# A change to a kernel

A Trainium2 kernel in raw Bass. Each change is traced through the code before it is run; then its result is given, and at the end why.

## The inputs

From the reference program:

~~~python
D_MODEL = 1024
BATCH = 1
SEQ = 512
DEPTH = 2
CHUNK = 64
N_MIXERS = 2
S5_GROUP = 16
S5_GROUPS = D_MODEL // S5_GROUP
S5_STATE = 64
S5_DT_MIN = 0.001
S5_DT_MAX = 0.1
S5_LAMBDA_RE_MAX = -1e-4
DA_HEADS = 8
DA_HEAD_DIM = D_MODEL // DA_HEADS // 2
DA_V_DIM = 2 * DA_HEAD_DIM
ROPE_THETA = 10000.0
Q_BLOCK = 128
MAX_POS_OFFSET = 65536
D_FF = 2816
CONV_WIDTH = 3
EPS = 1e-6
N_S5 = (DEPTH + 1) // 2
N_DA = DEPTH // 2
kernel_name = "hybrid_s5_diffattn_convffn_block"
~~~

The reference program's inputs, by name, type and shape:

~~~text
x: float32 [1, 512, 1024]
c: float32 [1, 1024]
positions: int32 [1, 512]
ada_w: float32 [2, 1024, 6144]
ada_b: float32 [2, 6144]
norm_g: float32 [2, 4, 1024]
s5_a_re: float32 [1, 64, 64]
s5_a_im: float32 [1, 64, 64]
s5_log_dt: float32 [1, 64]
s5_b_re: float32 [1, 64, 64, 16]
s5_b_im: float32 [1, 64, 64, 16]
s5_c_re: float32 [1, 64, 16, 64]
s5_c_im: float32 [1, 64, 16, 64]
s5_d: float32 [1, 1024]
s5_w_glu: float32 [1, 1024, 2048]
da_w_qkv: float32 [1, 1024, 3072]
da_w_o: float32 [1, 1024, 1024]
da_lq1: float32 [1, 64]
da_lk1: float32 [1, 64]
da_lq2: float32 [1, 64]
da_lk2: float32 [1, 64]
da_subln_g: float32 [1, 128]
ffn_w_in: float32 [2, 1024, 5632]
ffn_conv_w: float32 [2, 3, 5632]
ffn_conv_b: float32 [2, 5632]
ffn_w_out: float32 [2, 2816, 1024]
~~~

## The kernel

This version passes the check below. Parts that the changes do not touch are left out, as marked.

~~~python
import itertools
import math
from contextlib import ExitStack
from functools import partial
import numpy as np
import concourse.bass as bass
from concourse import mybir
F32 = mybir.dt.float32
F32R = mybir.dt.float32r
I32 = mybir.dt.int32
ALU = mybir.AluOpType
ACT = mybir.ActivationFunctionType
AXX = mybir.AxisListType.X
P = 128
D = 1024
SEQ = 512
KT = D // P
UNIT = 2048
# ... lines 19 to 21 left out
CG = 16
GROUPS = D // CG
PAIRS = GROUPS // 2
BL = 8
NB = SEQ // BL
OCTS = 4
PO = PAIRS // OCTS
LAM_MAX = -1e-4
HEADS = 8
HD = 64
# ... lines 32 to 40 left out
U_QK = U_V + N_V
# ... lines 42 to 48 stand in the diff
PI_A = 6.28125
PI_B = float(np.float32(round((TWO_PI - PI_A) * 2.0 ** 19) / 2.0 ** 19))
# ... lines 51 to 55 left out
def build(nc, a, out_t):
    ctx = ExitStack()
    with ctx:
        base = [nc.sbuf_base]
        def at(name, shape, dt, offset):
            return nc.alloc_sbuf_tensor_at(name, shape, dt, offset=offset)
# ... lines 62 to 65 left out
        def sb(name, shape, dt=F32):
            n = int(np.prod(shape[1:])) * 4
            return at(name, shape, dt, place(n))
        def sem(name):
            return ctx.enter_context(nc.semaphore(name))
        raw_at = place(2 * UNIT * 4)
# ... lines 72 to 77 left out
        h_at = place(2 * KT * SEQ * 4)
# ... lines 79 to 86 left out
        ada_ring = at("ada_ring", [P, 2, UNIT], F32, big_at + (JT - 8) * SEQ * 4)
        ada_acc = at("ada_acc", [P, 2, UNIT], F32, big_at + (2 * JT - 8) * SEQ * 4)
# ... lines 89 to 95 stand in the diff
        rot_s = at("rot_s", [P, PAIRS, NB], F32, x_at + PAIRS * NB * 4)
        lb_re = at("lb_re", [P, PAIRS, BL, CG], F32, h_at)
        lb_im = at("lb_im", [P, PAIRS, BL, CG], F32, h_at + PAIRS * BL * CG * 4)
        o = big_at
# ... lines 100 to 113 stand in the diff
        v_re = at("v_re", [P, PO * NB], F32, o); o += PO * NB * 4
        v_ni = at("v_ni", [P, PO * NB], F32, o); o += PO * NB * 4
        bc_par = at("bc_par", [P, 4, PAIRS, CG], F32, o)
# ... lines 117 to 123 stand in the diff
        blk16 = at("blk16", [P, KT, CG], F32, o); o += P * 4
# ... lines 125 to 140 left out
        ca = sb("ca", [P, 2, SEQ])
        cb = sb("cb", [P, 2, SEQ])
        sq = sb("sq", [P, 2, SEQ])
        ssum = sb("ssum", [P, SEQ])
# ... lines 145 to 147 left out
        s5s = at("s5s", [P, 32, PAIRS], F32, s5_at)
        diag = at("diag", [P, QT, P], F32, s5_at)
        on = at("on", [P, QT, P], F32, s5_at + SEQ * 4)
        ident = sb("ident", [P, P])
        ones = sb("ones", [P, P])
        modt = sb("modt", [P, 2, 48])
        ada_b = sb("ada_b", [P, 2, 48])
        norm_g = sb("norm_g", [P, 2, 4, KT])
        pre_a = sb("pre_a", [P, 4, KT])
# ... lines 157 to 163 stand in the diff
        gmask = sb("gmask", [P, BL])
        sub_g = sb("sub_g", [P, 1])
# ... lines 166 to 175 stand in the diff
                                               sem("x_in"), sem("bc_in"))
        pos_in, lam_in = sem("pos_in"), sem("lam_in")
        out_stored = sem("out_stored")
        dve_step, act_step, pool_step = sem("dve_step"), sem("act_step"), sem("pool_step")
        sel_ready = sem("sel_ready")
        ident_ready, const_ready, cond_ready = (sem("ident_ready"), sem("const_ready"),
# ... lines 182 to 202 stand in the diff
        y_tile, sqa_ready, yg_ready, sqc_ready = (sem("y_tile"), sem("sqa_ready"), sem("yg_ready"),
# ... lines 204 to 232 left out
        rot_init, rot_first, rot_copy = sem("rot_init"), sem("rot_first"), sem("rot_copy")
# ... lines 234 to 238 left out
        def wait(eng, s, n):
            if isinstance(n, int) and n <= 0:
                return
            eng.wait_ge(s, n)
# ... lines 243 to 246 left out
        def y5_bank(piece):
            return 4 if piece % 2 else 6
# ... lines 249 to 251 left out
        def wait_x(eng, r, f):
# ... lines 253 to 256 left out
            else:
# ... lines 258 to 267 stand in the diff
            if r == 2:
# ... lines 269 to 275 left out
                eng.wait_ge(y_tile, 5 * (r - 1) + 3 * (f // 4) + f % 4 + 1)
# ... lines 277 to 314 stand in the diff
            for piece in range(2, OCTS):
                load_toeplitz(piece)
            sp.wait_ge(hx_re, OCTS)
            sp.wait_ge(hx_im, OCTS)
            sp.dma_start(x[:], a["x_t"].rearrange("(t p) s -> p t s", p=P)).then_inc(x_in, 16)
            def load_unit(n, s, half):
                sp.wait_ge(split_lo, n - 1)
                sp.dma_start(raw[:, s, :], a["units"][n]).then_inc(raw_landed[s], 16)
            def load_ada(m, s):
                wait(sp, ada_added, m - 1)
                sp.dma_start(ada_ring[:, s, :], a["ada_w"][m + N_ADA_PE]).then_inc(ada_landed[s], 16)
# ... lines 326 to 364 left out
        def _(pool):
            steps = [0]
            def link(ins):
                steps[0] += 1
                ins.then_inc(pool_step, 1)
                pool.wait_ge(pool_step, steps[0])
# ... lines 371 to 373 left out
            nc.gpsimd.memset(ones[:], 1.0).then_inc(const_ready, 1)
# ... lines 375 to 389 stand in the diff
                return v.unsqueeze(2).broadcast_to([P, PAIRS, CG])
            n_rows = {}
            def complex_rows(dr, di, pr, pi, vr, vi, done):
                nc.gpsimd.tensor_tensor(dr, pr, vr, ALU.mult).then_inc(pool_step, 1)
                nc.gpsimd.tensor_tensor(ta, pi, vi, ALU.mult).then_inc(pool_step, 1)
                nc.gpsimd.tensor_tensor(di, pr, vi, ALU.mult).then_inc(pool_step, 1)
                steps[0] += 3
                link(nc.gpsimd.tensor_tensor(tb, pi, vr, ALU.mult))
                nc.gpsimd.tensor_tensor(dr, dr, ta, ALU.subtract).then_inc(done, 1)
# ... lines 399 to 407 stand in the diff
            while m < NB:
# ... lines 409 to 414 left out
                if n > 0:
# ... lines 416 to 419 left out
                    link(nc.gpsimd.tensor_tensor(t, is_, em_c, ALU.mult))
# ... lines 421 to 439 stand in the diff
                link(nc.gpsimd.tensor_copy(dst, s5s[:, 18, g].unsqueeze(2).broadcast_to([P, PO, NB])))
                nc.gpsimd.memset(dst[:, :, 0], 0.0).then_inc(decay_ready, 1)
# ... lines 442 to 445 left out
            def ffn_low(layer, lo=0, hi=JT):
                def body(j, s, half):
                    pool.wait_ge(gelu_done, j + (layer * JT + 1))
                    pool.wait_ge(conv_done, 2 * j + (2 * layer * JT + 2))
                    nc.gpsimd.tensor_tensor(ca[:, s, :], ca[:, s, :], cb[:, s, :], ALU.mult).then_inc(g_ready, 1)
# ... lines 451 to 501 left out
        def _(act):
            A = nc.scalar.activation
            for i, (dst, name) in enumerate(((cond[:, 0, :], "c_cols"), (ada_b[:], "ada_b"),
# ... lines 505 to 507 left out
                act.dma_start(dst, a[name]).then_inc(small_in, 16)
            act.wait_ge(par_in, 16)
            A(s5s[:, 3, :], s5s[:, 2, :], ACT.Tanh, scale=1.0 / 16).then_inc(tanh_ready, 1)
            act.wait_ge(small_in, 16 * 7)
            A(cond[:, 1, :], cond[:, 0, :], ACT.Silu).then_inc(cond_ready, 1)
            act.wait_ge(tanh_arg, 1)
# ... lines 514 to 549 stand in the diff
                for g in range(2 * PO * piece, 2 * PO * (piece + 1)):
# ... lines 551 to 562 stand in the diff
                    act.wait_ge(unit_done, n - 1)
                A(whi[:, s, :], raw[:, s, :], ACT.Copy).then_inc(split_hi, 1)
            def z_steps(piece):
                act.wait_ge(y5_psum, piece + 1)
                wait(act, zt_psum, piece)
# ... lines 568 to 571 left out
            def zt_steps(piece):
                for b in range(2):
                    act.wait_ge(zt_psum, piece + 1)
                    for g2 in range(2):
                        dst = hhi[:, 2 * piece + g2, :].rearrange("p (b t) -> p t b", t=BL)
                        src = psum[:, 2 + b, :].rearrange("p (t g b) -> p g t b", t=4, g=2)
                        ins = A(dst[:, 4 * b:4 * b + 4, :], src[:, g2], ACT.Copy)
# ... lines 579 to 584 stand in the diff
                    split_high(piece, piece, 0)
            def x_square(f):
                act.wait_ge(x_in, 16)
                wait(act, xsq_added, f - 2 if f > 2 else 0)
                A(x_sq[:, f % 2, :] if f else x_sum[:], x[:, f, :], ACT.Square).then_inc(xsq_ready, 1)
            def glu_squares(f):
                y, g = y_glu[:, f, :], gate[:, 0, f:f + 1]
                act.wait_ge(y_ready, f + 1)
                wait(act, sum_a, f - 2 if f > 2 else 0)
                A(sq[:, f % 2, :] if f else ssum[:], y, ACT.Square).then_inc(sqa_ready, 1)
# ... lines 595 to 791 left out
        def _(dve):
            steps = [0]
            TT, TS, STT = nc.vector.tensor_tensor, nc.vector.tensor_scalar, nc.vector.scalar_tensor_tensor
            def count(ins):
                steps[0] += 1
                return ins.then_inc(dve_step, 1)
            def here():
                dve.wait_ge(dve_step, steps[0])
            def link(ins):
                count(ins)
                here()
            def signal(s):
                here()
                dve.sem_inc(s, 1)
            def rsqrt(dst, src, scale, lk, op=ALU.mult):
                w = dst.shape[1]
                v, t = nwt[:, 0, 0:w], nwt[:, 1, 0:w]
                lk(TS(v, src, scale, EPS, op, ALU.add))
                lk(TS(t.bitcast(I32), v.bitcast(I32), 1, None, ALU.logical_shift_right))
                lk(TS(dst.bitcast(I32), t.bitcast(I32), -1.0, RSQRT_MAGIC, ALU.mult, ALU.add))
                for i in range(3):
                    lk(TT(t, dst, dst, ALU.mult))
                    lk(STT(t, t, -0.5, v, ALU.mult, ALU.mult))
                    lk(STT(dst, t, 1.5, dst, ALU.add, ALU.mult))
            def reduced(dst_sin, dst_cos, ang, t, lk):
                lk(TS(t, ang, 1.0 / TWO_PI, ROUND, ALU.mult, ALU.add))
                lk(TS(t, t, -ROUND, None, ALU.add))
                lk(STT(dst_sin, t, -PI_A, ang, ALU.mult, ALU.add))
                lk(STT(dst_sin, t, -PI_B, dst_sin, ALU.mult, ALU.add))
                lk(STT(dst_sin, t, -PI_C, dst_sin, ALU.mult, ALU.add))
                lk(TS(dst_sin, dst_sin, PI_CLAMP, -PI_CLAMP, ALU.min, ALU.max))
                lk(STT(dst_cos, dst_sin, -1.0, dst_sin, ALU.mult, ALU.max))
                lk(TS(dst_cos, dst_cos, -1.0, math.pi / 2, ALU.mult, ALU.add))
            dve.wait_ge(ident_ready, 1)
# ... lines 826 to 839 stand in the diff
                link(nc.vector.reciprocal(t1, t0))
# ... lines 841 to 846 left out
            link(TS(lam_re, a_re, LAM_MAX, None, ALU.min))
# ... lines 848 to 855 stand in the diff
            exp_from_tanh(mag, S[8])
            link(TT(S[18], mag, mag, ALU.mult))
            link(TT(S[18], S[18], S[18], ALU.mult))
            link(TT(S[18], S[18], S[18], ALU.mult))
# ... lines 860 to 869 stand in the diff
                def over(v):
                    return v.broadcast_to([P, m, PAIRS])
                qr, qi = over(pw_re[:, m:m + 1, :]), over(pw_im[:, m:m + 1, :])
                pr, pi = pw_re[:, 1:1 + m, :], pw_im[:, 1:1 + m, :]
                nr, ni = pw_re[:, m + 1:2 * m + 1, :], pw_im[:, m + 1:2 * m + 1, :]
                ta, tb = s5s[:, 20:20 + m, :], s5s[:, 24:24 + m, :]
# ... lines 876 to 894 left out
            link(TT(f_im, f_im, t0, ALU.mult))
# ... lines 896 to 927 stand in the diff
                    link(TT(modt[:, layer, c], psum[:, 7, 48 * layer + KT * ch:48 * layer + KT * ch + KT],
                            ada_b[:, layer, c], ALU.add))
                for ch in chunks:
                    sub, kind = ch // 3, ch % 3
                    c = slice(KT * ch, KT * ch + KT)
                    if kind == 1:
                        link(STT(pre_a[:, 2 * layer + sub, :], modt[:, layer, c], 1.0,
                                 norm_g[:, layer, 2 * sub, :], ALU.add, ALU.mult))
# ... lines 936 to 970 stand in the diff
            W = PO * NB
            def flat(v):
                return v.rearrange("p g b -> p (g b)")
            def split_low(n, s, half):
                dve.wait_ge(split_hi, n + 1)
                TT(wlo[:, s, :], raw[:, s, :], whi[:, s, :].bitcast(F32), ALU.subtract).then_inc(split_lo, 1)
            def zt_low(piece):
                for b in range(2):
                    dve.wait_ge(zt_hi, 2 * piece + b + 1)
                    for g2 in range(2):
                        src = psum[:, 2 + b, :].rearrange("p (t g b) -> p g t b", t=4, g=2)[:, g2]
                        dst = hlo[:, 2 * piece + g2, :].rearrange("p (b t) -> p t b", t=BL)
# ... lines 983 to 1160 left out
            def second_half_low(layer):
                c = slice(UNIT // 2, UNIT)
                dve.wait_ge(split_hi, U_FIN[layer] + 2)
                TT(wlo[:, 1, c], raw[:, 1, c], whi[:, 1, c].bitcast(F32),
                   ALU.subtract).then_inc(split_lo, 1)
            def glu(i, s):
                dve.wait_ge(sig_ready, i + 1)
                TT(y_glu[:, i, :], psum[:, 2 * s, :], ca[:, s, :], ALU.mult).then_inc(y_ready, 1)
                if i < N_GLU - 1:
                    split_low(i + 2, s, None)
                    if i < KT // 2:
                        if i:
# ... lines 1173 to 1178 stand in the diff
            first_half_low(0)
# ... lines 1180 to 1323 left out
        def _(pe):
# ... lines 1325 to 1384 stand in the diff
                wait(pe, in_read, piece)
                for i, inb in enumerate((inb_re, inb_im)):
                    for j in range(PO):
                        for g2 in range(2):
                            gp = PO * piece + j
                            ins = M(psum[64 * g2:64 * g2 + 64, i, NB * j:NB * j + NB],
                                    inb[:, gp, 64 * g2:64 * g2 + 64], u[:, 2 * gp + g2, :],
                                    start=True, stop=True)
                ins.then_inc(in_psum, 1)
# ... lines 1394 to 1396 left out
            def local(piece):
# ... lines 1398 to 1410 stand in the diff
                for i, (cl, landed) in enumerate(((cl_re, hx_re), (cl_im, hx_im))):
                    pe.wait_ge(landed, piece + 1)
                    for j in range(PO):
                        for g2 in range(2):
                            rows = slice(64 * g2, 64 * g2 + 64)
                            ins = M(out_of(piece, j, g2), hx[piece % 2][rows, i, j, 0:NB],
                                    cl[rows, PO * piece + j, 1:, :].rearrange("p k c -> p (k c)"),
                                    start=False, stop=(i == 1), skip_group_check=True)
# ... lines 1419 to 1452 stand in the diff
                w = slice(P * step, P * step + P)
# ... lines 1454 to 1474 left out
            pe.wait_ge(split_lo, 1)
# ... lines 1476 to 1481 stand in the diff
            pe.wait_ge(xsq_added, KT - 1)
# ... lines 1483 to 1744 left out
    rows = w.reshape(2, KT, P, 3, UNIT)
    first = rows[0].transpose(2, 0, 1, 3).reshape(3 * KT, P, UNIT)
    one, two, three = rows[1].transpose(2, 0, 1, 3)
    both = np.stack([two[4:], three[:4]], axis=1).reshape(KT, P, UNIT)
    return np.concatenate([first, one, two[:4], both, three[4:]])
def _cols(v):
    return v.reshape(-1, P).T
def _layout(inp):
# ... lines 1753 to 1761 left out
    return {
# ... lines 1763 to 1765 left out
        "s5_bc": np.stack([state(inp["s5_b_re"][0]), state(inp["s5_b_im"][0]),
# ... lines 1767 to 1773 stand in the diff
        "sub_g": inp["da_subln_g"][0][:, None],
        "rope_c": np.stack([np.tile(inv, P // half), sign], axis=1),
# ... lines 1776 to 1784 left out
    inp = {k: np.asarray(v) for k, v in inputs.items()}
# ... lines 1786 to 1793 left out
~~~

## The check

Each version is built for the chip and then run in the instruction-level simulator with its race detector on. The run must end, and the outputs must be finite and agree with the reference within bounds. A version can fail by a data race, a semaphore race, a deadlock, NaN or inf, wrong values, a read of memory that it has not written, or a refusal by the build. The simulator fills memory that was never written with NaN and refuses most reads of bytes that still belong to an earlier tile.

## Change 1, to the kernel above

~~~diff
--- before.py
+++ after.py
@@ -42,7 +42,7 @@
 U_WO = U_QK + N_QK
 N_UNITS = U_FOUT[1] + N_FOUT
 N_ADA_PE = 3 * KT
-N_ADA0 = 5
+ADA0_SLOT = (0, 1, 2, 3, 4, 0, 1, 2, 3, 4, 0, 1, 0, 1, 0, 5, 6, 1, 0, 5, 6, 1, 0, 5)
 THIRD = UNIT // P
 FOUT_K = 4
 TWO_PI = 2.0 * math.pi
@@ -89,7 +89,9 @@
         glu_sq = at("glu_sq", [P, 2, SEQ], F32, big_at + KT * SEQ * 4)
         x_sq = at("x_sq", [P, 2, SEQ], F32, big_at + (KT + 2) * SEQ * 4)
         x_sum = at("x_sum", [P, SEQ], F32, big_at + (KT + 4) * SEQ * 4)
-        ada0_raw = at("ada0_raw", [P, N_ADA0, UNIT], F32, raw_at)
+        ada0_raw = [at(f"ada0_raw{i}", [P, UNIT], F32,
+                       raw_at + i * UNIT * 4 if i < 5 else h_at + PAIRS * BL * CG * 4 + (i - 5) * UNIT * 4)
+                    for i in range(7)]
         inb_re = at("inb_re", [P, PAIRS, P], F32, w_at)
         inb_im = at("inb_im", [P, PAIRS, P], F32, w_at + PAIRS * P * 4)
         rot_c = at("rot_c", [P, PAIRS, NB], F32, x_at)
@@ -100,14 +102,10 @@
         u = at("u", [P, GROUPS, NB], F32, o); o += GROUPS * NB * 4
         cl_re = at("cl_re", [P, PAIRS, BL + 1, CG], F32, o); o += PAIRS * (BL + 1) * CG * 4
         cl_im = at("cl_im", [P, PAIRS, BL + 1, CG], F32, o); o += PAIRS * (BL + 1) * CG * 4
-        toep, kpad, bd = [], None, []
+        kx = at("kx", [P, BL, 2 * PO, CG], F32, h_at + 4 * SEQ * 4)
+        toep = []
         for i in range(2):
-            toep.append(at(f"toep{i}", [P, 2 * PO, BL * CG], F32, o))
-            if i == 0:
-                bd = [at("bd_re", [P, PAIRS, 2 * CG], F32, o),
-                      at("bd_im", [P, PAIRS, 2 * CG], F32, o + PAIRS * 2 * CG * 4)]
-            else:
-                kpad = at("kpad", [P, KT, (2 * BL - 1) * CG], F32, o)
+            toep.append(at(f"toep{i}", [P, BL, 2 * PO, CG], F32, o))
             o += 2 * PO * BL * CG * 4
         pw_re = at("pw_re", [P, BL + 1, PAIRS], F32, o)
         pw_im = at("pw_im", [P, BL + 1, PAIRS], F32, o + (BL + 1) * PAIRS * 4)
@@ -117,7 +115,7 @@
         hx = []
         for i in range(2):
             hx.append(at(f"hx{i}", [P, 2, PO, NB + 1], F32, o)); o += 2 * PO * (NB + 1) * 4
-        bb = at("bb", [P, 2, PAIRS, CG], F32, o)
+        kb_im = at("kb_im", [P, PAIRS, CG], F32, o)
         z = at("z", [P, BL, PO, CG], F32, o); o += BL * PO * CG * 4
         decay = at("decay", [P, PO, NB], F32, o); o += PO * NB * 4
         sel16 = at("sel16", [P, BL, CG], F32, o); o += P * 4
@@ -157,7 +155,7 @@
         gate = sb("gate", [P, 4, KT])
         convp = sb("convp", [P, 2, JT, 2, 4])
         cond = sb("cond", [P, 2, KT])
-        dskip = sb("dskip", [P, KT])
+        dskip = sb("dskip", [P, 2 * PO])
         col = sb("col", [P, 8])
         nwt = sb("nwt", [P, 4, NB])
         stat = sb("stat", [P, 48])
@@ -166,10 +164,9 @@
         rope_c = sb("rope_c", [P, 2])
         assert base[0] <= nc.sbuf_usable_end, (base[0], nc.sbuf_usable_end)
         psum = ctx.enter_context(nc.psum_tensor("psum", [P, 8, 512], F32))
-        krows = nc.dram_tensor("toeplitz_rows", [D, (2 * BL - 1) * CG], F32).ap()
         raw_landed = [sem("raw_landed0"), sem("raw_landed1")]
         split_hi, split_lo, unit_done = sem("split_hi"), sem("split_lo"), sem("unit_done")
-        ada0_landed = [sem(f"ada0_landed{i}") for i in range(N_ADA0)]
+        ada0_landed = [sem(f"ada0_landed{i}") for i in range(7)]
         ada_landed = [sem("ada_landed0"), sem("ada_landed1")]
         ada_used, ada_added, acc_clear = sem("ada_used"), sem("ada_added"), sem("acc_clear")
         par_in, small_in, u_in, x_in, bc_in = (sem("par_in"), sem("small_in"), sem("u_in"),
@@ -182,21 +179,19 @@
                                                 sem("cond_ready"))
         tanh_ready, sine_arg, sine_ready = sem("tanh_ready"), sem("sine_arg"), sem("sine_ready")
         tanh_arg = sem("tanh_arg")
-        pw_ready, bb_ready, bd_ready = sem("pw_ready"), sem("bb_ready"), sem("bd_ready")
-        lb_dve, lb_pool, cl_dve, cl_pool, row0_ready, rot_ready = (
-            sem("lb_dve"), sem("lb_pool"), sem("cl_dve"), sem("cl_pool"), sem("row0_ready"),
-            sem("rot_ready"))
+        pw_ready, bb_ready, b_copied, c_copied, kb_ready = (
+            sem("pw_ready"), sem("bb_ready"), sem("b_copied"), sem("c_copied"), sem("kb_ready"))
+        lb_dve, cl_dve, cl_pool, row0_ready, rot_ready, row_clear = (
+            sem("lb_dve"), sem("cl_dve"), sem("cl_pool"), sem("row0_ready"), sem("rot_ready"),
+            sem("row_clear"))
         row_copied, mod0_psum = sem("row_copied"), sem("mod0_psum")
         u_normed, uab_ready = sem("u_normed"), sem("uab_ready")
         inb_psum, inb_ready = sem("inb_psum"), sem("inb_ready")
-        k_psum, k_copied, k_ready, k_stored = (sem("k_psum"), sem("k_copied"), sem("k_ready"),
-                                               sem("k_stored"))
-        kzero = sem("kzero")
+        k_psum, k_copied, k_ready, toep_clear = (sem("k_psum"), sem("k_copied"), sem("k_ready"),
+                                                 sem("toep_clear"))
         toep_in = [sem("toep_in0"), sem("toep_in1")]
-        usq_ready, usq_added, usum_ready, uvar_psum = (sem("usq_ready"), sem("usq_added"),
-                                                       sem("usum_ready"), sem("uvar_psum"))
+        usq_ready, usq_summed = sem("usq_ready"), sem("usq_summed")
         mod_psum, mod_ready, mod_read = sem("mod_psum"), sem("mod_ready"), sem("mod_read")
-        row_turned = sem("row_turned")
         umod_rhs, umod_psum, u_ready = sem("umod_rhs"), sem("umod_psum"), sem("u_ready")
         in_psum, in_read, hx_re, hx_im, scanned = (sem("in_psum"), sem("in_read"), sem("hx_re"),
                                                    sem("hx_im"), sem("scanned"))
@@ -258,10 +253,8 @@
                 eng.wait_ge(x_dve, KT * r - before + f + 1 - n)
         def wait_low(eng, r, f):
             eng.wait_ge(h_low, KT * r + f + 1)
-        def ada0_slot(n):
-            return n % N_ADA0 if n < KT else n % 2
         def ada0_count(n):
-            return 16 * (n // N_ADA0 + 1 if n < KT else (n - KT) // 2 + 3)
+            return 16 * ADA0_SLOT[:n + 1].count(ADA0_SLOT[n])
         def y_bank(r, f):
             return (0, 1, 2, 3, 4, 5, 0, 1)[f] if r == 2 else (f + 4) % 8
         def wait_y(eng, r, f):
@@ -277,38 +270,36 @@
         def shift_col(r):
             layer, ffn = (r + 1) // 2, (r + 1) % 2
             return layer, 24 * ffn
-        POOL_LB, POOL_CL = (6, 7), (7, 8)
+        POOL_CL = (5, 6, 7, 8)
         block = ctx.enter_context(nc.Block())
         @block.sync
         def _(sp):
             sp.dma_start(s5s[:, 0:3, :], a["s5_par"]).then_inc(par_in, 16)
+            sp.dma_start(bc_par[:], a["s5_bc"]).then_inc(bc_in, 16)
             def load_ada0(n):
-                wait(sp, ada_used, n + 1 - N_ADA0 if n < KT else n - 2 if n < KT + 2 else n - 1)
-                slot = ada0_slot(n)
-                sp.dma_start(ada0_raw[:, slot, :], a["ada_w"][n]).then_inc(ada0_landed[slot], 16)
-            sp.wait_ge(small_in, 16 * 7)
-            load_ada0(0)
-            load_ada0(1)
-            sp.dma_start(bc_par[:], a["s5_bc"]).then_inc(bc_in, 16)
-            sp.dma_start(u[:], a["x_blocks"].rearrange("p (g b) -> p g b", g=GROUPS)).then_inc(u_in, 16)
-            for n in range(2, N_ADA_PE):
-                load_ada0(n)
-            kt = krows.rearrange("(t p) k -> p t k", p=P)
-            def store_rows(b):
-                sp.wait_ge(k_ready, b + 1)
-                sp.dma_start(kt[:, 4 * b:4 * b + 4, :], kpad[:, 4 * b:4 * b + 4, :]).then_inc(k_stored, 16)
-                sp.wait_ge(k_stored, 16 * b + 16)
+                slot = ADA0_SLOT[n]
+                older = [m for m in range(n) if ADA0_SLOT[m] == slot]
+                if older:
+                    sp.wait_ge(ada_used, older[-1] + 1)
+                elif slot >= 5:
+                    sp.wait_ge(inb_psum, 16)
+                sp.dma_start(ada0_raw[slot][:], a["ada_w"][n]).then_inc(ada0_landed[slot], 16)
             def load_toeplitz(piece):
                 wait(sp, toep_used, piece - 1)
-                for s in range(BL):
-                    src = krows[2 * PO * CG * piece:2 * PO * CG * (piece + 1), CG * s:CG * s + BL * CG]
-                    sp.dma_start(toep[piece % 2][CG * s:CG * (s + 1), :, :],
-                                 src.rearrange("(g c) k -> c g k", c=CG)).then_inc(toep_in[piece % 2], 16)
-            store_rows(0)
-            sp.wait_ge(k_psum, 2)
+                for lag in range(BL):
+                    sp.dma_start(toep[piece % 2][CG * lag:CG * (lag + 1), BL - 1 - lag:, :, :],
+                                 kx[32 * piece:32 * piece + CG, 0:lag + 1, :, :]).then_inc(toep_in[piece % 2], 16)
+            sp.wait_ge(small_in, 16 * 7)
+            sp.dma_start(u[:], a["x_blocks"].rearrange("p (g b) -> p g b", g=GROUPS)).then_inc(u_in, 16)
+            for n in range(19):
+                load_ada0(n)
+            sp.wait_ge(toep_clear, 2)
+            sp.wait_ge(k_ready, 1)
             load_toeplitz(0)
-            store_rows(1)
+            for n in range(19, 23):
+                load_ada0(n)
             load_toeplitz(1)
+            load_ada0(23)
             sp.wait_ge(ada_used, N_ADA_PE)
             for n in range(2):
                 sp.dma_start(raw[:, n, :], a["units"][n]).then_inc(raw_landed[n], 16)
@@ -375,15 +366,10 @@
             nc.gpsimd.memset(col[:, 0:1], 1.0 / D).then_inc(const_ready, 1)
             nc.gpsimd.memset(rot_c[:, :, 0], 1.0).then_inc(rot_init, 1)
             nc.gpsimd.memset(rot_s[:, :, 0], 0.0).then_inc(rot_init, 1)
-            for q in range(8):
-                pool.wait_ge(usq_ready, q + 1)
-                if q == 0:
-                    nc.gpsimd.tensor_copy(ssum[:], sq[:, 0, :]).then_inc(usq_added, 1)
-                else:
-                    pool.wait_ge(usq_added, q)
-                    nc.gpsimd.tensor_tensor(ssum[:], ssum[:], sq[:, q % 2, :], ALU.add).then_inc(usq_added, 1)
+            for i in range(2):
+                nc.gpsimd.memset(toep[i][:], 0.0).then_inc(toep_clear, 1)
             pool.wait_ge(pw_ready, 1)
-            pool.wait_ge(bb_ready, 1)
+            pool.wait_ge(bc_in, 16)
             ta = cb[:, 0, :].rearrange("p (g c) -> p g c", c=CG)
             tb = cb[:, 1, :].rearrange("p (g c) -> p g c", c=CG)
             def over_c(v):
@@ -399,9 +385,9 @@
                 nc.gpsimd.tensor_tensor(di, di, tb, ALU.add).then_inc(done, 1)
                 n_rows[done] = n_rows.get(done, 0) + 2
                 pool.wait_ge(done, n_rows[done])
-            for s in POOL_LB:
-                pr, pi = over_c(pw_re[:, s, :]), over_c(pw_im[:, s, :])
-                complex_rows(lb_re[:, :, s, :], lb_im[:, :, s, :], pr, pi, bb[:, 0], bb[:, 1], lb_pool)
+            for k in POOL_CL:
+                complex_rows(cl_re[:, :, k, :], cl_im[:, :, k, :], over_c(pw_re[:, k, :]),
+                             over_c(pw_im[:, k, :]), bc_par[:, 2], bc_par[:, 3], cl_pool)
             pool.wait_ge(rot_first, 1)
             pool.wait_ge(rot_init, 2)
             m = 1
@@ -421,19 +407,14 @@
                     link(nc.gpsimd.tensor_tensor(os, os, t, ALU.add))
                 m *= 2
             nc.gpsimd.memset(col[:, 7:8], 0.0).then_inc(rot_ready, 1)
-            for k in POOL_CL:
-                complex_rows(cl_re[:, :, k, :], cl_im[:, :, k, :], over_c(pw_re[:, k, :]),
-                             over_c(pw_im[:, k, :]), bc_par[:, 2], bc_par[:, 3], cl_pool)
             pool.wait_ge(small_in, 16 * 7)
             pool.wait_ge(sel_ready, 1)
-            tk = cb[:, 0, 0:KT * CG].rearrange("p (t c) -> p t c", c=CG)
-            link(nc.gpsimd.tensor_tensor(tk, sel16[:, 0:1, :].broadcast_to([P, KT, CG]),
-                                         dskip[:].unsqueeze(2).broadcast_to([P, KT, CG]), ALU.mult))
-            for b in range(2):
-                pool.wait_ge(k_copied, b + 1)
-                k0 = kpad[:, 4 * b:4 * b + 4, (BL - 1) * CG:BL * CG]
-                nc.gpsimd.tensor_tensor(k0, k0, tk[:, 4 * b:4 * b + 4, :], ALU.add).then_inc(k_ready, 1)
-            pool.wait_ge(k_ready, 2)
+            tk = cb[:, 0, 0:2 * PO * CG].rearrange("p (q c) -> p q c", c=CG)
+            link(nc.gpsimd.tensor_tensor(tk, sel16[:, 0:1, :].broadcast_to([P, 2 * PO, CG]),
+                                         dskip[:].unsqueeze(2).broadcast_to([P, 2 * PO, CG]), ALU.mult))
+            pool.wait_ge(k_copied, 4)
+            nc.gpsimd.tensor_tensor(kx[:, 0], kx[:, 0], tk, ALU.add).then_inc(k_ready, 1)
+            pool.wait_ge(k_ready, 1)
             for piece in range(OCTS):
                 wait(pool, scanned, piece - 1)
                 dst, g = decays[piece % 2], slice(PO * piece, PO * piece + PO)
@@ -514,36 +495,36 @@
             A(s5s[:, 8, :], s5s[:, 6, :], ACT.Tanh, scale=0.5).then_inc(tanh_ready, 1)
             act.wait_ge(sine_arg, 1)
             A(s5s[:, 13:17, :], s5s[:, 9:13, :], ACT.Sin).then_inc(sine_ready, 1)
+            act.wait_ge(bc_in, 16)
+            for i in range(2):
+                A(psum[:, 5 + i, :].rearrange("p (g c) -> p g c", c=CG), bc_par[:, i], ACT.Copy).then_inc(b_copied, 1)
             act.wait_ge(u_in, 16)
             uf = u[:, :, :].rearrange("p g b -> p (g b)")
             for q in range(8):
-                wait(act, usq_added, q - 1)
+                wait(act, usq_summed, q - 1)
                 A(sq[:, q % 2, :], uf[:, SEQ * q:SEQ * (q + 1)], ACT.Square).then_inc(usq_ready, 1)
-            act.wait_ge(bc_in, 16)
+            act.wait_ge(bb_ready, 1)
+            for i in range(2):
+                A(psum[:, 5 + i, :].rearrange("p (g c) -> p g c", c=CG), bc_par[:, 2 + i], ACT.Copy).then_inc(c_copied, 1)
+            for i, lb in enumerate((lb_re, lb_im)):
+                A(lb[:, :, 0, :], psum[:, 3 + i, :].rearrange("p (g c) -> p g c", c=CG), ACT.Copy).then_inc(row0_ready, 1)
+            A(kb_im[:], psum[:, 4, :].rearrange("p (g c) -> p g c", c=CG), ACT.Copy, scale=-1.0).then_inc(kb_ready, 1)
             for i, cl in enumerate((cl_re, cl_im)):
                 A(cl[:, :, 0, :], bc_par[:, 2 + i], ACT.Copy).then_inc(row0_ready, 1)
-            act.wait_ge(bb_ready, 1)
-            for i, lb in enumerate((lb_re, lb_im)):
-                A(lb[:, :, 0, :], bb[:, i], ACT.Copy).then_inc(row0_ready, 1)
             def copy_row(third):
                 act.wait_ge(ada_used, KT * third + KT)
                 if third == 2:
                     act.wait_ge(mod0_psum, 1)
-                for b in range(4):
-                    ins = A(sq[32 * b:32 * b + 1, third % 2, :], psum[32 * b:32 * b + 1, third % 2, :], ACT.Copy)
-                ins.then_inc(row_copied, 1)
-            act.wait_ge(usq_added, 8)
+                A(sq[:, third % 2, :], psum[:, 2, :], ACT.Copy).then_inc(row_copied, 1)
             copy_row(0)
+            act.wait_ge(ada_used, 10)
             for t in range(16):
                 act.wait_ge(inb_psum, t + 1)
                 dst = (inb_re if t < 8 else inb_im)[:, 4 * (t % 8):4 * (t % 8) + 4, :]
-                A(dst, psum[:, 2 + t % 2, :].rearrange("p (g k) -> p g k", g=4), ACT.Copy).then_inc(inb_ready, 1)
-                if t == 8:
-                    copy_row(1)
-            copy_row(2)
+                A(dst, psum[:, 3 + t % 2, :].rearrange("p (g k) -> p g k", g=4), ACT.Copy).then_inc(inb_ready, 1)
             act.wait_ge(umod_psum, 1)
             uab = s5s[:, 22:26, :].rearrange("p a g -> p (a g)")
-            A(uab, psum[:, 6, NB:NB + 2 * GROUPS], ACT.Copy).then_inc(uab_ready, 1)
+            A(uab, psum[:, 7, P:P + 2 * GROUPS], ACT.Copy).then_inc(uab_ready, 1)
             act.wait_ge(uab_ready, 1)
             for piece in range(OCTS):
                 act.wait_ge(u_normed, piece + 1)
@@ -551,12 +532,14 @@
                     ins = A(u[:, g, :], u[:, g, :], ACT.Identity, scale=uab[:, g:g + 1],
                             bias=uab[:, GROUPS + g:GROUPS + g + 1])
                 ins.then_inc(u_ready, 1)
+                if piece == 0:
+                    act.wait_ge(k_psum, 1)
+                    for b in range(4):
+                        A(kx[:, :, 4 * b:4 * b + 4, :].rearrange("p k j c -> p j k c"),
+                          psum[:, 3 + b, :].rearrange("p (j k c) -> p j k c", j=4, k=BL),
+                          ACT.Copy).then_inc(k_copied, 1)
                 if piece == 1:
-                    act.wait_ge(kzero, 1)
-                    for b in range(2):
-                        act.wait_ge(k_psum, b + 1)
-                        A(kpad[:, 4 * b:4 * b + 4, (BL - 1) * CG:],
-                          psum[:, 4 + b, :].rearrange("p (t k) -> p t k", t=4), ACT.Copy).then_inc(k_copied, 1)
+                    copy_row(1)
             def split_high(n, s, half):
                 act.wait_ge(raw_landed[s], 16 * half + 16)
                 if not isinstance(n, int) or n >= 2:
@@ -579,6 +562,8 @@
                     ins.then_inc(zt_hi, 1)
             for piece in range(OCTS):
                 z_steps(piece)
+                if piece == 0:
+                    copy_row(2)
                 zt_steps(piece)
                 if piece < 2:
                     act.wait_ge(in_psum, 2 * piece + 2)
@@ -826,14 +811,12 @@
             link(nc.vector.tensor_reduce(sel16[:, 0, :], ident[:].rearrange("p (b c) -> p c b", c=CG), AXX, ALU.add))
             link(nc.vector.tensor_copy(sel16[:, 1:, :], sel16[:, 0:1, :].broadcast_to([P, BL - 1, CG])))
             link(nc.vector.tensor_reduce(gmask[:], ident[:].rearrange("p (b c) -> p b c", c=CG), AXX, ALU.add))
+            link(TS(blk16[:], gmask[:].unsqueeze(2).broadcast_to([P, KT, CG]), 1.0 / D, None, ALU.mult))
             signal(sel_ready)
-            count(TS(blk16[:], gmask[:].unsqueeze(2).broadcast_to([P, KT, CG]), 1.0 / D, None, ALU.mult))
-            count(nc.vector.memset(bd[0][:], 0.0))
-            count(nc.vector.memset(bd[1][:], 0.0))
-            nc.vector.memset(kpad[:, :, 0:(BL - 1) * CG], 0.0).then_inc(kzero, 1)
+            nc.vector.memset(psum[:, 2, :], 0.0).then_inc(row_clear, 1)
             S = [s5s[:, i, :] for i in range(32)]
             a_re, a_im = S[0], S[1]
-            dt, lam_re, dre, dim_ = S[4], S[5], S[6], S[7]
+            dt, lam_re, dre, dim_ = S[4], S[5], S[6], S[26]
             t0, t1, t2, t3 = S[28], S[29], S[30], S[31]
             def exp_from_tanh(dst, t):
                 link(TS(t0, t, -1.0, 1.0, ALU.mult, ALU.add))
@@ -848,8 +831,7 @@
             TT(dre, lam_re, dt, ALU.mult).then_inc(tanh_arg, 1)
             link(TT(dim_, a_im, dt, ALU.mult))
             link(TS(S[27], dim_, float(BL), None, ALU.mult))
-            reduced(S[9], S[10], dim_, t0, link)
-            reduced(S[11], S[12], S[27], t0, link)
+            reduced(s5s[:, 9:11, :], s5s[:, 11:13, :], s5s[:, 26:28, :], s5s[:, 28:30, :], link)
             signal(sine_arg)
             dve.wait_ge(tanh_ready, 2)
             mag = S[17]
@@ -860,10 +842,10 @@
             dve.wait_ge(sine_ready, 1)
             count(nc.vector.memset(pw_re[:, 0, :], 1.0))
             count(nc.vector.memset(pw_im[:, 0, :], 0.0))
-            count(TT(pw_re[:, 1, :], mag, S[14], ALU.mult))
+            count(TT(pw_re[:, 1, :], mag, S[15], ALU.mult))
             link(TT(pw_im[:, 1, :], mag, S[13], ALU.mult))
             dve.wait_ge(rot_init, 2)
-            nc.vector.tensor_copy(rot_s[:, :, 1], S[15]).then_inc(rot_copy, 1)
+            nc.vector.tensor_copy(rot_s[:, :, 1], S[14]).then_inc(rot_copy, 1)
             dve.wait_ge(rot_copy, 1)
             nc.vector.tensor_copy(rot_c[:, :, 1], S[16]).then_inc(rot_first, 1)
             for m in (1, 2, 4):
@@ -896,32 +878,26 @@
             signal(pw_ready)
             def over_c(v):
                 return v.unsqueeze(2).broadcast_to([P, PAIRS, CG])
-            ta = ca[:, 0, :].rearrange("p (g c) -> p g c", c=CG)
-            tb = ca[:, 1, :].rearrange("p (g c) -> p g c", c=CG)
-            def complex_rows(dr, di, pr, pi, vr, vi, done=None):
-                count(TT(dr, pr, vr, ALU.mult))
+            def bank(b):
+                return psum[:, b, :].rearrange("p (g c) -> p g c", c=CG)
+            ta, tb = bank(0), bank(1)
+            def complex_rows(dr, di, pr, pi, vr, vi, xr=None, xi=None):
+                xr, xi = (dr, di) if xr is None else (xr, xi)
+                count(TT(xr, pr, vr, ALU.mult))
                 count(TT(ta, pi, vi, ALU.mult))
-                count(TT(di, pr, vi, ALU.mult))
+                count(TT(xi, pr, vi, ALU.mult))
                 link(TT(tb, pi, vr, ALU.mult))
-                count(TT(dr, dr, ta, ALU.subtract))
-                link(TT(di, di, tb, ALU.add))
-            dve.wait_ge(bc_in, 16)
-            complex_rows(bb[:, 0], bb[:, 1], over_c(f_re), over_c(f_im), bc_par[:, 0], bc_par[:, 1])
-            for g2 in range(2):
-                rows = slice(64 * g2, 64 * g2 + 64)
-                cols = slice(CG * g2, CG * g2 + CG)
-                nc.vector.tensor_copy(bd[0][rows, :, cols], bb[rows, 0]).then_inc(bd_ready, 1)
-                TS(bd[1][rows, :, cols], bb[rows, 1], -1.0, None, ALU.mult).then_inc(bd_ready, 1)
-            dve.wait_ge(bd_ready, 4)
+                count(TT(dr, xr, ta, ALU.subtract))
+                link(TT(di, xi, tb, ALU.add))
+            def lb_rows(steps_):
+                for m in steps_:
+                    complex_rows(lb_re[:, :, m, :], lb_im[:, :, m, :], over_c(pw_re[:, m, :]),
+                                 over_c(pw_im[:, m, :]), bank(3), bank(4))
+            dve.wait_ge(b_copied, 2)
+            xr, xi = (ca[:, i, :].rearrange("p (g c) -> p g c", c=CG) for i in range(2))
+            complex_rows(bank(3), bank(4), over_c(f_re), over_c(f_im), bank(5), bank(6), xr, xi)
             signal(bb_ready)
-            dve.wait_ge(usq_added, 8)
-            us = nwt[:, 2, :]
-            nc.vector.tensor_reduce(us, ssum[:].rearrange("p (g b) -> p b g", g=8), AXX, ALU.add).then_inc(usum_ready, 1)
-            for s in range(1, BL):
-                if s not in POOL_LB:
-                    complex_rows(lb_re[:, :, s, :], lb_im[:, :, s, :], over_c(pw_re[:, s, :]),
-                                 over_c(pw_im[:, s, :]), bb[:, 0], bb[:, 1])
-            signal(lb_dve)
+            lb_rows(range(1, 5))
             def modulation(layer, chunks):
                 for ch in chunks:
                     c = slice(KT * ch, KT * ch + KT)
@@ -936,35 +912,33 @@
                     if kind == 2:
                         link(TT(gate[:, 2 * layer + sub, :], modt[:, layer, c],
                                 norm_g[:, layer, 2 * sub + 1, :], ALU.mult))
-            dve.wait_ge(uvar_psum, 1)
-            urs = nwt[:, 3, :]
-            rsqrt(urs, psum[:, 6, 0:NB], 1.0, link)
+            dve.wait_ge(usq_summed, 8)
+            us, urs, urs_p = nwt[:, 2, :], nwt[:, 3, :], psum[:, 7, 256:256 + NB]
+            link(nc.vector.tensor_reduce(us, psum[:, 7, :].rearrange("p (g b) -> p b g", g=8), AXX, ALU.add))
+            rsqrt(urs, us, 1.0, link)
+            link(nc.vector.tensor_copy(urs_p, urs))
             G = 2 * PO
             for piece in range(OCTS):
                 g = slice(G * piece, G * piece + G)
-                TT(u[:, g, :], u[:, g, :], urs.unsqueeze(1).broadcast_to([P, G, NB]),
+                TT(u[:, g, :], u[:, g, :], urs_p.unsqueeze(1).broadcast_to([P, G, NB]),
                    ALU.mult).then_inc(u_normed, 1)
-            def output_powers(ks):
-                for k in ks:
-                    if k not in POOL_CL:
-                        complex_rows(cl_re[:, :, k, :], cl_im[:, :, k, :], over_c(pw_re[:, k, :]),
-                                     over_c(pw_im[:, k, :]), bc_par[:, 2], bc_par[:, 3])
+            lb_rows(range(5, BL))
+            signal(lb_dve)
             dve.wait_ge(mod0_psum, 1)
             modulation(0, (0, 1))
             um = ca[:, 0, 0:2 * GROUPS].rearrange("p (a t g) -> p a t g", a=2, t=KT)
             for i, v in enumerate((pre_a[:, 0, :], modt[:, 0, 0:KT])):
                 TT(um[:, i], v.unsqueeze(2).broadcast_to([P, KT, BL]),
                    gmask[:].unsqueeze(1).broadcast_to([P, KT, BL]), ALU.mult).then_inc(umod_rhs, 1)
-            dve.wait_ge(umod_psum, 1)
-            output_powers(range(1, BL // 2))
-            signal(cl_dve)
-            output_powers(range(BL // 2, BL + 1))
+            dve.wait_ge(c_copied, 2)
+            for k in range(1, BL + 1):
+                if k not in POOL_CL:
+                    complex_rows(cl_re[:, :, k, :], cl_im[:, :, k, :], over_c(pw_re[:, k, :]),
+                                 over_c(pw_im[:, k, :]), bank(5), bank(6))
             signal(cl_dve)
             dve.wait_ge(cl_pool, 2 * len(POOL_CL))
             dve.wait_ge(row0_ready, 4)
-            dve.wait_ge(mod_psum, 2)
-            modulation(0, (2, 3, 4, 5))
-            signal(mod_read)
+            dve.wait_ge(umod_psum, 1)
             for i in range(2):
                 count(nc.vector.memset(hx[i][:, :, :, 0], 0.0))
             dve.wait_ge(rot_ready, 1)
@@ -1173,6 +1147,10 @@
                             x_square_add(2 * i)
                         x_square_add(2 * i + 1)
                     ada_step(i, s, i // 2 + 1, i, 0)
+                if i == 0:
+                    dve.wait_ge(mod_psum, 2)
+                    modulation(0, (2, 3, 4, 5))
+                    signal(mod_read)
                 tile_sums(0, i)
             for i in range(N_GLU - 1):
                 glu(i, i % 2)
@@ -1325,60 +1303,53 @@
             M = nc.tensor.matmul
             def ada_unit(n):
                 third, k = divmod(n, KT)
-                pe.wait_ge(ada0_landed[ada0_slot(n)], ada0_count(n))
+                pe.wait_ge(ada0_landed[ADA0_SLOT[n]], ada0_count(n))
                 if k == 0:
-                    wait(pe, row_copied, third - 1)
+                    wait(pe, row_copied, third)
                 for b in range(4):
-                    ins = M(psum[32 * b:32 * b + 1, third % 2, :], cond[:, 1, k:k + 1],
-                            ada0_raw[:, ada0_slot(n), 512 * b:512 * b + 512],
+                    ins = M(psum[32 * b:32 * b + 1, 2, :], cond[:, 1, k:k + 1],
+                            ada0_raw[ADA0_SLOT[n]][:, 512 * b:512 * b + 512],
                             start=(k == 0), stop=(k == KT - 1))
                 ins.then_inc(ada_used, 1)
             def turn_row(third):
                 pe.wait_ge(row_copied, third + 1)
-                if third:
-                    pe.wait_ge(mod_psum if third > 1 else mod0_psum, 1)
-                for b in range(4):
-                    rows = slice(32 * b, 32 * b + 1)
-                    for q in range(4):
-                        f = THIRD * third + 4 * b + q
-                        ins = M(psum[:, 7, f:f + 1], sq[rows, third % 2, P * q:P * q + P], ones[rows, 0:1],
-                                start=True, stop=True)
-                    if b < 3:
-                        ins.then_inc(row_turned, 1)
-                        pe.wait_ge(row_turned, 3 * third + b + 1)
+                for q in range(4):
+                    out = psum[:, 7, THIRD * third:THIRD * third + THIRD].rearrange("p (b q) -> p q b", q=4)
+                    ins = M(out[:, q], sq[:, third % 2, P * q:P * q + P], ident[:, 0:P:32], start=True, stop=True)
                 ins.then_inc(mod_psum if third else mod0_psum, 1)
             def reduce_acc(slot, col0):
                 for f in range(THIRD):
                     ins = M(psum[:, 7, col0 + f:col0 + f + 1], ada_acc[:, slot, P * f:P * f + P],
                             ones[:, 0:1], start=True, stop=True)
                 ins.then_inc(mod_psum, 1)
+            pe.wait_ge(sel_ready, 1)
+            for q in range(8):
+                pe.wait_ge(usq_ready, q + 1)
+                M(psum[:, 7, :], blk16[:].rearrange("p g c -> p (g c)"), sq[:, q % 2, :], start=(q == 0),
+                  stop=(q == 7)).then_inc(usq_summed, 1)
             pe.wait_ge(cond_ready, 1)
+            pe.wait_ge(row_clear, 1)
             for n in range(KT):
                 ada_unit(n)
-                if n == 5:
-                    pe.wait_ge(usum_ready, 1)
-                    M(psum[:, 6, 0:NB], blk16[:].rearrange("p g c -> p (g c)"), nwt[:, 2, :],
-                      start=True, stop=True).then_inc(uvar_psum, 1)
+            pe.wait_ge(u_normed, OCTS)
             turn_row(0)
-            for n in range(KT, 2 * KT):
+            for n in range(KT, 12):
                 ada_unit(n)
-            pe.wait_ge(lb_pool, 2 * len(POOL_LB))
             pe.wait_ge(lb_dve, 1)
             pe.wait_ge(row0_ready, 4)
+            pe.wait_ge(kb_ready, 1)
             for t in range(16):
                 wait(pe, inb_ready, t - 1)
                 lb = lb_re if t < 8 else lb_im
                 for q in range(4):
-                    ins = nc.tensor.transpose(psum[:, 2 + t % 2, P * q:P * q + P],
+                    ins = nc.tensor.transpose(psum[:, 3 + t % 2, P * q:P * q + P],
                                               lb[:, 4 * (t % 8) + q].rearrange("p t c -> p (t c)"), ident[:])
                 ins.then_inc(inb_psum, 1)
-                if t % 2:
-                    ada_unit(2 * KT + t // 2)
             pe.wait_ge(umod_rhs, 2)
-            M(psum[:, 6, NB:NB + 2 * GROUPS], sel16[:].rearrange("p t c -> p (t c)"),
+            M(psum[:, 7, P:P + 2 * GROUPS], sel16[:].rearrange("p t c -> p (t c)"),
               ca[:, 0, 0:2 * GROUPS], start=True, stop=True).then_inc(umod_psum, 1)
-            turn_row(1)
-            turn_row(2)
+            for n in range(12, 15):
+                ada_unit(n)
             pe.wait_ge(inb_ready, 16)
             def inputs(piece):
                 pe.wait_ge(u_ready, piece + 1)
@@ -1398,13 +1369,11 @@
                 pe.wait_ge(toep_in[piece % 2], 16 * BL * (piece // 2 + 1))
                 wait(pe, z_ready, 2 * (piece - 1))
                 if piece == 0:
-                    pe.wait_ge(mod_read, 1)
-                if y5_bank(piece) == 4:
-                    pe.wait_ge(k_copied, 2)
+                    pe.wait_ge(k_copied, 4)
                 for j in range(PO):
                     for g2 in range(2):
                         ins = M(out_of(piece, j, g2), u[:, 2 * (PO * piece + j) + g2, :],
-                                toep[piece % 2][:, 2 * j + g2, :], start=(j % 4 == 0), stop=False,
+                                toep[piece % 2][:, :, PO * g2 + j, :], start=(j % 4 == 0), stop=False,
                                 skip_group_check=True)
                 ins.then_inc(toep_used, 1)
             def carried(piece):
@@ -1419,34 +1388,41 @@
                 ins.then_inc(y5_psum, 1)
             def back(piece):
                 pe.wait_ge(z_ready, 2 * piece + 2)
+                pe.wait_ge(row_copied, 3)
                 wait(pe, zt_lo, 2 * piece)
                 for t in range(BL):
                     ins = nc.tensor.transpose(psum[:, 2 + t // 4, P * (t % 4):P * (t % 4) + P],
                                               z[:, t].rearrange("p g c -> p (g c)"), ident[:])
                 ins.then_inc(zt_psum, 1)
+            pe.wait_ge(cl_dve, 1)
             inputs(0)
-            for kh in range(2):
-                pe.wait_ge(cl_dve, kh + 1)
-                if kh:
-                    pe.wait_ge(cl_pool, 2)
-                ks = slice(kh * BL // 2, (kh + 1) * BL // 2)
-                for t in range(KT):
-                    for q in range(4):
-                        gp = 4 * t + q
-                        c0 = P * (t % 4) + kh * P // 2
-                        out = psum[32 * q:32 * q + 32, 4 + t // 4, c0:c0 + P // 2]
-                        for i, cl in enumerate((cl_re, cl_im)):
-                            ins = M(out, bd[i][:, gp, :], cl[:, gp, ks, :].rearrange("p k c -> p (k c)"),
+            pe.wait_ge(cl_pool, 2 * len(POOL_CL))
+            for j in range(PO):
+                for i in range(2):
+                    for piece in range(OCTS):
+                        gp = PO * piece + j
+                        for g2 in range(2):
+                            rows = slice(64 * g2, 64 * g2 + 64)
+                            ins = M(psum[32 * piece:32 * piece + CG, 3 + 2 * g2 + j // 4,
+                                         P * (j % 4):P * (j % 4) + P],
+                                    kb_im[rows, gp, :] if i else lb_re[rows, gp, 0, :],
+                                    (cl_im if i else cl_re)[rows, gp, 0:BL, :].rearrange("p k c -> p (k c)"),
                                     start=(i == 0), stop=(i == 1), skip_group_check=True)
-                    if kh and t % 4 == 3:
-                        ins.then_inc(k_psum, 1)
-            pe.wait_ge(cl_pool, 2 * len(POOL_CL))
-            for piece in range(OCTS):
+            ins.then_inc(k_psum, 1)
+            for n in (15, 16):
+                ada_unit(n)
+            inputs(1)
+            for n in (17, 18):
+                ada_unit(n)
+            local(0)
+            carried(0)
+            for n in range(19, N_ADA_PE):
+                ada_unit(n)
+            for piece in range(1, OCTS):
                 if piece + 1 < OCTS:
                     inputs(piece + 1)
                 local(piece)
-                if piece:
-                    back(piece - 1)
+                back(piece - 1)
                 carried(piece)
             def gemm_step(s, step, hi, lo, bank=None, w_hi=None, w_lo=None):
                 half, k = divmod(step, KT)
@@ -1476,6 +1452,8 @@
             first_unit((0, 1))
             back(OCTS - 1)
             first_unit(range(2, KT)).then_inc(unit_done, 1)
+            turn_row(1)
+            turn_row(2)
             glu(1, 1, 0)
             pairs(pe, 2, N_GLU - 2, glu)
             glu(N_GLU - 2, 0, None)
@@ -1767,7 +1745,8 @@
                            state(inp["s5_c_re"][0].transpose(0, 2, 1)),
                            state(inp["s5_c_im"][0].transpose(0, 2, 1))], axis=1),
         "c_cols": _cols(inp["c"][0]),
-        "d_cols": _cols(inp["s5_d"][0]),
+        "d_cols": np.pad(inp["s5_d"][0].reshape(OCTS, PO, 2, CG).transpose(0, 3, 2, 1).reshape(OCTS, CG, 2 * PO),
+                         ((0, 0), (0, CG), (0, 0))).reshape(P, 2 * PO),
         "ada_b": np.stack([_cols(v) for v in inp["ada_b"]], axis=1),
         "norm_g": np.stack([np.stack([_cols(v) for v in g], axis=1) for g in inp["norm_g"]], axis=1),
         "conv_par": conv.reshape(2, 4, 2, JT, P).transpose(4, 0, 3, 2, 1),
~~~

### Trace

1. Hunks in order.
- `ADA0_SLOT` replaces `N_ADA0`, and seven `ada0_raw` tiles are made: five from `raw_at`, two on `lb_im`'s bytes.
- `kx` is placed at `h_at + 4*SEQ*4`. `toep` is reshaped; `kpad`, `bd`, `bb` and `krows` go; `kb_im` is added; `dskip` becomes [P,16].
- Semaphores are renamed or added (`b_copied`, `c_copied`, `kb_ready`, `row_clear`, `toep_clear`, `usq_summed`).
- SP: new load order, and Toeplitz loads taken from `kx` in SBUF.
- Pool: clears `toep`, makes four `cl` rows, adds `tk` to `kx`.
- ACT: copies B, then C, to banks 5 and 6; copies banks 3 and 4 into lb row 0 and `kb_im`; copies the ada row from bank 2.
- DVE: banks 0, 1, 3, 4 for complex rows; sine arguments are paired; rsqrt goes through bank 7; `modulation(0, (2, 3, 4, 5))` moves into `glu`.
- PE: u sums in bank 7, ada rows in bank 2, K products in banks 3 to 6, `turn_row(1)` and `turn_row(2)` moved late.
- The host lays out `d_cols` anew.

2. Ada slots. Does any load overwrite live data? Slots by n are 0..4, 0..4, 0, 1, 0, 1, 0, 5, 6, 1, 0, 5, 6, 1, 0, 5: 24 entries. n=5 waits `ada_used` 1; n=18 waits 15; n=23 waits 20. n=15 and n=16 have no older user and wait `inb_psum` 16, when all `lb_im` transposes are done. The counts from `ADA0_SLOT[:n + 1].count` match. If the w region follows raw, slots 2 to 4 cover `inb`; their last n is 9, and ACT has `act.wait_ge(ada_used, 10)` before writing `inb`. Closed.

3. `kx` covers h_at+8192 to 16384, the upper half of `lb_re` (16384 bytes). Its last `lb_re` reader is the K product on PE, and ACT waits `k_psum` 1 before writing it. If `hhi` begins at `h_at`, its tiles 4 to 7 lie here; they need `zt_psum` 3, from `back(2)`, issued after `local(3)`, which waits `toep_in[1]` at 16*8*2 = 256. The Toeplitz reads are then complete.

4. Toeplitz count: eight lag DMAs of +16 give 128 per load, and `local` waits 128, 128, 256, 256. Each lag writes positions 7-lag to 7, which is lag+1 places, matching `0:lag + 1`. The rest stays zero from `toep_clear`. Shapes agree.

5. Deadlock question. SP stops for `k_ready` after n=18. PE needs n=15..18 and `row_copied` 2 at n=16. ACT gives `k_copied`, then `copy_row(1)` after `ada_used` 16, reached at n=15. `local(0)` needs only load 0; loads 19 to 22 need `ada_used` up to 19, given before `local(0)`. Load 23 needs 20, and PE gives it after `carried(0)`. No cycle.

6. Sine pairing: S[9], S[10] are the angles of 1 and BL steps, S[11], S[12] their cosine forms. After Sin, S[13] = sin1, S[14] = sin8, S[15] = cos1, S[16] = cos8. The new uses, `mag, S[15]` and `rot_s` from `S[14]`, agree.

7. Operands: `TT(dr, xr, ta, ...)` has SBUF `xr` and PSUM `ta`, and the product rows have SBUF `pr` with a PSUM bank. One PSUM tensor input each, which is legal. Pool's new operands are all SBUF.

8. Ada row: `copy_row` reads all 128 partitions of bank 2. DVE zeroed it before `row_clear`, and M=1 products leave the inactive partitions' data untouched. `ident[:, 0:P:32]` picks rows 0, 32, 64, 96, and `out[:, q]` has columns 4b+q. Correct. `sq[:, 0]` is reused after `ada_used` 8, which follows the PE sums in order.

9. Banks 3 and 4 after `signal(bb_ready)`. DVE goes straight to `lb_rows(range(1, 5))`, whose rows read `bank(3), bank(4)`: `TT(xr, pr, vr)`, `TT(ta, pi, vi)`, and so on, sixteen reads over four rows. ACT, released by the same `act.wait_ge(bb_ready, 1)`, makes two C copies into banks 5 and 6, then issues `A(lb[:, :, 0, :], psum[:, 3 + i, :]...)` for i=0 and 1, and `A(kb_im[:], psum[:, 4, :]...)`. Does a wait separate the two engines? ACT has none between `bb_ready` and these three reads. DVE's next wait, `usq_summed`, comes after the four rows, and its own `dve_step` waits order only DVE. `row0_ready` and `kb_ready` are waited by PE before the transposes and by DVE only before the `hx` clears. All 128 partitions are involved, so every quadrant is shared.

10. Do two reads matter? The Trainium skill's page on PSUM says that every pairing of two different engines on one bank and quadrant raises `PSUM_COLLISION`, ScalarE read with VectorE read included, and that colliding reads mostly return wrong data. ACT's two copies are short against four rows of six DVE operations, so overlap is the natural schedule. Before the change row 0 was copied from `bb` in SBUF, where shared reads are harmless. This one stays open.

11. The moved modulation. `glu` issues `y_ready` on its first trip, and only afterwards waits `mod_psum` 2 and runs `modulation(0, (2, 3, 4, 5))`, whose chunk 2 writes `gate[:, 0, :]`. In ACT, `glu_squares` takes `g = gate[:, 0, f:f + 1]` and for f=0 waits only `y_ready` 1 in its printed lines. Formerly the gate was written on DVE before any `y_ready`, so that wait covered it; now it does not. The line that uses `g` is left out, so whether another wait stands before it is not shown. A second possible unordered pair, a write against a read of SBUF.

12. The remaining bank uses. `turn_row(0)` follows `u_normed` 4, so bank 7's DVE reads have ended. The K product in banks 3 to 6 follows `cl_dve` and `inb_ready` 16. `inputs(0)` into banks 0 and 1 follows `cl_dve`. `back` waits `row_copied` 3 before reusing bank 2. `turn_row(1)` reads `sq[:, 1]` before PE's `glu(1, ...)`, so `glu_squares(1)` cannot overwrite it first. These close.

13. Forecast: addresses, counts and order of loads hold. The fault met first is ACT and DVE in banks 3 and 4 together after `bb_ready`, with nothing ordering them; the gate read after `y_ready` is a likely second of the same class. A bank conflict or data race is the expected report, with some doubt over whether the detector counts read against read.

Verdict before the run: it fails with a data race (chance of passing: 24 in 100).

### Result

The version failed with a data race.

~~~text
PsumBankConflict: PSUM bank conflict (core 0): Activation READ(psum) and the earlier DVE READ(psum) both use PSUM bank 3, partitions 0-31, and nothing orders them: the earlier instruction is DVE instruction #78 and engine Activation is only synchronized with DVE instructions through #74.
Prior Instruction I-2435 : DVE TensorTensor out=[dt.float32@psum_set+512:[[4096, 128], [1, 512]]] in=[dt.float32@pw_im_85_set+32:[[288, 128], [1, 32], [0, 16]], dt.float32@psum_set+1536:[[4096, 128], [1, 512]]] op=AluOpType.mult  update:S[dve_step]++1
Current Instruction I-1043 : ACT Activation out=[dt.float32@lb_re_76_set:[[4096, 128], [128, 32], [1, 16]]] in=[dt.float32@psum_set+1536:[[4096, 128], [1, 512]], 0, 1, 0] func=ActivationFunctionType.Copy  update:S[row0_ready]++1
~~~

## Trying a fix

Step 9 found it: the Activation read of bank 3 is the `lb_re` row-0 copy, DVE #78 a `pw_im` product in `lb_rows`; `bb_ready` orders only through #74. DVE must wait for ACT's last read, `kb_ready`. Step 11's likely gate race is mended by moving modulation before `y_ready`.

~~~diff
--- before.py
+++ after.py
@@ -898,4 +898,5 @@
             complex_rows(bank(3), bank(4), over_c(f_re), over_c(f_im), bank(5), bank(6), xr, xi)
             signal(bb_ready)
+            dve.wait_ge(kb_ready, 1)
             lb_rows(range(1, 5))
             def modulation(layer, chunks):
@@ -1139,4 +1140,8 @@
                    ALU.subtract).then_inc(split_lo, 1)
             def glu(i, s):
+                if i == 0:
+                    dve.wait_ge(mod_psum, 2)
+                    modulation(0, (2, 3, 4, 5))
+                    signal(mod_read)
                 dve.wait_ge(sig_ready, i + 1)
                 TT(y_glu[:, i, :], psum[:, 2 * s, :], ca[:, s, :], ALU.mult).then_inc(y_ready, 1)
@@ -1148,8 +1153,4 @@
                         x_square_add(2 * i + 1)
                     ada_step(i, s, i // 2 + 1, i, 0)
-                if i == 0:
-                    dve.wait_ge(mod_psum, 2)
-                    modulation(0, (2, 3, 4, 5))
-                    signal(mod_read)
                 tile_sums(0, i)
             for i in range(N_GLU - 1):
~~~

`kb_ready` follows all three ACT reads of banks 3 and 4, so DVE's rows come after them. ACT gets there with only `usq_summed` from PE, which needs no later DVE work. PE gives `mod_psum` 2 after its first unit without `y_ready`, so the earlier modulation should not deadlock, and `y_ready` then covers the gate. Bank uses in left-out lines remain the main risk. Chance of passing: 77 in 100.

The patched version passed the check.

The pass confirms that the added order ends the bank conflict; the patched version was not run on a chip. It cures the fault and keeps the product of `f_re`, `f_im` and B in PSUM, but all of DVE's `lb_rows` now come after ACT's three copies out of banks 3 and 4. "DVE must wait" is one choice: ACT's three reads could instead wait for all of DVE's `lb_rows`, though that was not run. Moving `modulation` answers a guess about left-out lines, may order more than needed, and was not tested alone.

## Why change 1 failed

The rule that decides the case is in the Trainium skill's page on PSUM: two engines may not use one bank and quadrant together, reads against reads included. Before the change, ACT copied row 0 from `bb` in SBUF, where shared reads are harmless. If the reads overlap on a chip, the page gives error 1004 and mostly wrong data for the colliding readers. Not run on a chip.

The trace in hindsight. The forecast was right, and by the true cause. Step 9 decided it, and step 10's rule holds; the message settles step 13's doubt whether the detector counts reads against reads. Two details of step 9 need mending: in the change DVE waits for `row0_ready` before the `hx` clears but never for `kb_ready`, and the unordered reads do not end with the four rows. ACT gives its last `usq_ready` before its copies, so `usq_summed` does not order them, and `lb_rows(range(5, BL))` was open to the same conflict.

Step 11's open doubt rested on left-out lines, and the runs leave it open: the first stopped at the bank conflict, and the patched version had already moved `modulation(0, (2, 3, 4, 5))` ahead of `y_ready`. Step 3 rested on a guess about where `hhi` begins, step 2 on where the w region starts.

To carry over. When a change moves a shared intermediate from SBUF into PSUM, check every pair of engines that use it: accesses of one bank and quadrant by two engines need an order between them, reads against reads included, though the shared reads in SBUF needed none.
